# A change to a kernel

A Trainium2 kernel in raw Bass for eight cores. Each change is traced through the code before it is run; then its result is given, and at the end why.

## The inputs

From the reference program:

~~~python
D_MODEL = 2048
BATCH = 8
SEQ = 4096
DEPTH = 1
DEC_BATCH = 16
DEC_SEQ = 2048
MIX_WIDTH = D_MODEL
HEAD_DIM = 128
ATTN_WIDTH = MIX_WIDTH // 2
N_HEADS = ATTN_WIDTH // HEAD_DIM
N_KV = 2
GROUP = N_HEADS // N_KV
KV_WIDTH = N_KV * HEAD_DIM
WINDOW = 128
BLOCK = 128
ROPE_THETA = 10000.0
GMLP_WIDTH = MIX_WIDTH - ATTN_WIDTH
GMLP_HEAD_DIM = 128
N_GMLP_HEADS = GMLP_WIDTH // GMLP_HEAD_DIM
CHUNK = 128
PLE_DIM = 256
EPS = 1e-6
IN_SPLITS = (
    ATTN_WIDTH,
    ATTN_WIDTH + KV_WIDTH,
    ATTN_WIDTH + 2 * KV_WIDTH,
    2 * ATTN_WIDTH + 2 * KV_WIDTH,
    2 * ATTN_WIDTH + 2 * KV_WIDTH + GMLP_WIDTH,
    2 * ATTN_WIDTH + 2 * KV_WIDTH + 2 * GMLP_WIDTH,
)
IN_WIDTH = 2 * ATTN_WIDTH + 2 * KV_WIDTH + 3 * GMLP_WIDTH
def setup_inputs(seed: int = 0) -> dict:
    key = jax.random.key(seed)
    ks = jax.random.split(key, 16)
    f = jnp.float32
    nrm = jax.random.normal
    return {
        "x_prompt": nrm(ks[0], (BATCH, SEQ, D_MODEL), f),
        "x_sample": nrm(ks[1], (DEC_BATCH, DEC_SEQ, D_MODEL), f),
        "p_prompt": nrm(ks[2], (DEPTH, BATCH, SEQ, PLE_DIM), f),
        "p_sample": nrm(ks[3], (DEPTH, DEC_BATCH, DEC_SEQ, PLE_DIM), f),
        "pre_norm_g": 1.0 + 0.05 * nrm(ks[4], (DEPTH, D_MODEL), f),
        "w_in": nrm(ks[5], (DEPTH, D_MODEL, IN_WIDTH), f) * D_MODEL ** -0.5,
        "attn_sink": 0.5 * nrm(ks[6], (DEPTH, N_HEADS), f),
        "gmlp_ln_g": 1.0 + 0.05 * nrm(ks[7], (DEPTH, GMLP_WIDTH), f),
        "gmlp_ln_b": 0.02 * nrm(ks[8], (DEPTH, GMLP_WIDTH), f),
        "gmlp_ws": nrm(ks[9], (DEPTH, N_GMLP_HEADS, CHUNK, CHUNK), f) * CHUNK ** -0.5,
        "gmlp_bs": 1.0 + 0.05 * nrm(ks[10], (DEPTH, N_GMLP_HEADS, CHUNK), f),
        "w_out": nrm(ks[11], (DEPTH, MIX_WIDTH, D_MODEL), f) * MIX_WIDTH ** -0.5,
        "post_norm_g": 1.0 + 0.05 * nrm(ks[12], (DEPTH, D_MODEL), f),
        "w_pe": nrm(ks[13], (DEPTH, PLE_DIM, D_MODEL), f) * PLE_DIM ** -0.5,
        "w_pg": nrm(ks[14], (DEPTH, D_MODEL, D_MODEL), f) * D_MODEL ** -0.5,
    }
~~~

## The kernel

This version passes the check below. Parts that the changes do not touch are left out, as marked.

~~~python
import math
from contextlib import ExitStack
import numpy as np
import concourse.bass as bass
import concourse.mybir as mybir
from concourse.bass_utils import run_bass_kernel_spmd
F32 = mybir.dt.float32
BF16 = mybir.dt.bfloat16
AF = mybir.ActivationFunctionType
ALU = mybir.AluOpType
AX = mybir.AxisListType
D = 2048
INW = 5632
NB = 4
EPS = 1e-6
SCALE = 128.0 ** -0.5
WIN_PIECE = {"kv": 2, "q0": 0, "q1": 1, "vg0": 7, "vg1": 8, "ga0": 3, "ga1": 4, "u0": 5, "u1": 6, "gg0": 9, "gg1": 10}
class Gate:
    def __init__(self, eng):
        self.eng = eng
        self.passed = {}
    def wait_ge(self, sem, value):
        if value > self.passed.get(sem.name, 0):
            self.passed[sem.name] = value
            self.eng.wait_ge(sem, value)
def build(seqs, rows_a, rows_b):
    nc = bass.Bass("TRN2", target_bir_lowering=False)
    def din(name, shape):
        return nc.dram_tensor(name, shape, F32, kind="ExternalInput").ap()
    xin = {"a": din("xa", [rows_a, D]), "b": din("xb", [rows_b, D])}
    pin = {"a": din("pa", [rows_a, 256]), "b": din("pb", [rows_b, 256])}
    yout = {"a": nc.dram_tensor("ya", [rows_a, D], F32, kind="ExternalOutput").ap(),
            "b": nc.dram_tensor("yb", [rows_b, D], F32, kind="ExternalOutput").ap()}
# ... lines 34 to 45 left out
    win_s = nc.dram_tensor("win_s", [11, 128, 8192], BF16).ap()
    wout_s = nc.dram_tensor("wout_s", [4, 128, 8192], BF16).ap()
    wpg_s = nc.dram_tensor("wpg_s", [4, 128, 8192], BF16).ap()
    with ExitStack() as st:
        st.enter_context(nc.allow_non_contiguous_dma(reason="tiny per-partition parameter loads"))
        def sb(name, shape, dt):
            return st.enter_context(nc.sbuf_tensor("sb_" + name, shape, dt))
        def sem(name):
            return st.enter_context(nc.semaphore(name))
# ... lines 55 to 64 left out
        oT = OTt[:, :].rearrange("p (h t) -> p h t", h=8)
# ... lines 66 to 72 left out
        PT = PTt[:, 0:3072].rearrange("p (u j c) -> p u j c", u=2, j=3)
        on = PTt[:, 3072:4096].rearrange("p (u c) -> p u c", u=2)
        xrl = [x[:, :].bitcast(F32) for x in (OTt, UTt, NNt, PTt)]
        x1b = [x[:, 0:2048] for x in (OTt, UTt, NNt, PTt)]
# ... lines 77 to 82 left out
        SC = sb("SC", [128, 4, 512], F32)
# ... lines 84 to 96 left out
        wsT = sb("wsT", [128, 8, 128], BF16)
        ident = sb("ident", [128, 128], BF16)
        ones = sb("ones", [128, 128], BF16)
        maskP = sb("maskP", [128, 128], BF16)
# ... lines 101 to 109 left out
        psum = [st.enter_context(nc.psum_tensor("ps%d" % i, [128, 512], F32)) for i in range(8)]
        psb = [p[:, :].bitcast(BF16) for p in psum]
        C_SSQX, C_RX = 0, 8
        C_GSUM, C_GSSQ, C_GMEAN, C_GMSQ, C_GR = 16, 24, 28, 32, 36
        C_YSSQ, C_YT, C_YR, C_DN = 40, 56, 60, 64
        def col(c):
            return stt[:, c:c + 1]
        w_in_v = w_in.rearrange("(kc p) n -> p kc n", p=128)
        w_out_v = w_out.rearrange("(kc p) n -> p kc n", p=128)
        w_pg_v = w_pg.rearrange("(kc p) n -> p kc n", p=128)
        w_pe_v = w_pe.rearrange("(kc p) n -> p kc n", p=128)
        bank_full = [sem("bank_full%d" % i) for i in range(8)]
        bank_taken = [sem("bank_taken%d" % i) for i in range(8)]
        setup_in = sem("setup_in")
        pool_setup = sem("pool_setup")
        act_setup = sem("act_setup")
        dve_setup = sem("dve_setup")
        wr_cast = [sem("wr_cast%d" % i) for i in range(2)]
        wr_kept = [sem("wr_kept%d" % i) for i in range(2)]
        wr_in = [sem("wr_in%d" % i) for i in range(2)]
        wpe_in = sem("wpe_in")
        xh_in = [sem("xh_in%d" % i) for i in range(3)]
        xr_in = [sem("xr_in%d" % i) for i in range(4)]
        hT_in = [sem("hT_in%d" % i) for i in range(2)]
        x1T_in = [sem("x1T_in%d" % i) for i in range(4)]
        cs_in = sem("cs_in")
        p_in = sem("p_in")
        out_done = [sem("out_done%d" % i) for i in range(4)]
        x_ssq = sem("x_ssq")
        x_var = sem("x_var")
        x_rms = sem("x_rms")
        hb_done = sem("hb_done")
        rope_done = sem("rope_done")
        masked = sem("masked")
        gv_ssq = sem("gv_ssq")
        g_var = sem("g_var")
        g_rms = sem("g_rms")
        nn_done = sem("nn_done")
        sp_done = sem("sp_done")
        am_done = sem("am_done")
        y_sq = sem("y_sq")
        y_var = sem("y_var")
        y_rms = sem("y_rms")
# ... lines 153 to 160 left out
        NT = len(tiles)
        NBLK = NB * NT
        def rows(g):
            T = tiles[g // NB]
            r0 = T["row0"] + (T["b0"] + g % NB) * 128
            return T["which"], slice(r0, r0 + 128)
        ROPES, ROPE0, MASK0 = [], [0], [0]
        for t, T in enumerate(tiles):
# ... lines 169 to 171 left out
        def v_blocks(t):
            T = tiles[t]
            return ([NB * t] if T["first"] else []) + [NB * t + 1, NB * t + 2, NB * t + 3] + ([] if T["last"] else [NB * t + 4])
        def near(t, ui):
            own = NB * t + ui % NB
            lo = NB * t if tiles[t]["first"] else NB * t - 1
            hi = NB * t + 3 if tiles[t]["last"] else NB * t + 4
            return own, [s for s in (own - 1, own, own + 1) if lo <= s <= hi]
        for t in range(NT):
            MASK0.append(MASK0[-1] + sum(len(near(t, ui)[1]) - 1 for ui in range(8)))
        def masks_up_to(t, ui):
            return MASK0[t] + sum(len(near(t, u)[1]) - 1 for u in range(ui + 1))
        def kv_slot(g):
            return (g - 1) % 8
        def window(t):
            return [g for g in range(NB * t + 5, NB * t + 9) if g < NBLK]
        XROOM = {g: (g % 3 if g < 5 else ((g - 5) % 4) % 3) for g in range(NBLK)}
        XLOADS, XBEFORE = {}, {}
# ... lines 190 to 193 left out
        PIECES = []
# ... lines 195 to 200 left out
        POS = {p: n for n, p in enumerate(PIECES)}
        NPC = len(PIECES)
        PIECE_IN, KEPT = [], {}
# ... lines 204 to 212 left out
        PS = {}
        block = st.enter_context(nc.Block())
        def filled(g, key):
            bank, use = PS[key]
            g.wait_ge(bank_full[bank], use + 1)
            return bank
        def taken(g, key):
            bank, use = PS[key]
            g.wait_ge(bank_taken[bank], use + 1)
        def last_key(n):
            nm, t = PIECES[n]
            if nm == "kv":
                return ("v", t, (len(v_blocks(t)) - 1) // 2)
            if nm[:2] == "pg":
                return ("pga", t, int(nm[2]), 3)
            if nm[0] == "w" or nm[:2] == "vg":
                return (nm[:-1], t, int(nm[-1]), 3)
            return (nm[:-1], t, 4 * int(nm[-1]) + 3)
        def h_landed(g, blk):
            g.wait_ge(hT_in[blk % 2], 16 * (blk // 2 + 1))
        @block.tensor
        def _(eng):
            g = Gate(eng)
            def take(key):
                n = len(PS)
                bank, use = n % 8, n // 8
                PS[key] = (bank, use)
                g.wait_ge(bank_taken[bank], use)
                return bank
            def weights(nm, t):
                n = POS[(nm, t)]
                g.wait_ge(*PIECE_IN[n])
                return n % 2
            def mm_feat(t, key, ws, cg):
                k = take(key)
                c0 = 512 * (t % 2)
                for kc in range(16):
                    ins = eng.matmul(psum[k][:, :], lhsT=wr[:, ws, kc * 512 + cg * 128:kc * 512 + (cg + 1) * 128],
                                     rhs=hT[:, kc, c0:c0 + 512], start=(kc == 0), stop=(kc == 15))
                ins.then_inc(bank_full[k], 1)
            def att_qk(t, ui):
                n, gr = ui % NB, ui // NB
                own, js = near(t, ui)
                g.wait_ge(rope_done, ROPE0[t + 1] - 4 + 4 * gr)
                for jj, s in enumerate(js):
                    k = take(("qk", t, ui, jj))
                    c0 = 128 * kv_slot(s)
                    eng.matmul(psum[k][:, :].rearrange("p (h q) -> p h q", h=4), lhsT=kT[:, gr, c0:c0 + 128],
                               rhs=qT[:, 4 * gr:4 * gr + 4, n * 128:(n + 1) * 128],
                               start=True, stop=True).then_inc(bank_full[k], 1)
            def att_pv(t, ui):
                gr = ui // NB
                own, js = near(t, ui)
                for half in range(2):
                    k = take(("o", t, ui, half))
                    g.wait_ge(masked, masks_up_to(t, ui))
                    for jj in range(len(js)):
                        taken(g, ("qk", t, ui, jj))
                    for j in range((len(v_blocks(t)) + 1) // 2):
                        taken(g, ("v", t, j))
                    for h2 in range(2):
                        h = 2 * half + h2
                        for jj, s in enumerate(js):
                            ins = eng.matmul(psum[k][:, h2 * 129:(h2 + 1) * 129],
                                             lhsT=PT[:, ui % 2, jj, h * 128:(h + 1) * 128],
                                             rhs=vv[:, kv_slot(s), gr, 0:129],
                                             start=(jj == 0), stop=(jj == len(js) - 1))
                    ins.then_inc(bank_full[k], 1)
            def att_turn(t, ui):
                k = take(("T", t, ui))
                taken(g, ("o", t, ui, 0))
                taken(g, ("o", t, ui, 1))
                for h in range(4):
                    ins = eng.transpose(out=psb[k][:, h * 128:(h + 1) * 128], in_=on[:, ui % 2, h * 128:(h + 1) * 128],
                                        identity=ident[:, :])
                ins.then_inc(bank_full[k], 1)
            def att(t, s):
                if s % 2 == 1:
                    if 0 <= s - 5 < 16:
                        att_turn(t, (s - 5) // 2)
                    if 0 <= s - 3 < 16:
                        att_pv(t, (s - 3) // 2)
                elif s < 16:
                    att_qk(t, s // 2)
            def last_stage(t, with_att):
                for i in range(4):
                    ws = weights("pg%d" % i, t)
                    for b in range(NB):
                        if with_att:
                            att(t + 1, 4 * i + b)
                        k_a, k_b = take(("pga", t, i, b)), take(("pgb", t, i, b))
                        g.wait_ge(x1T_in[b], 16 * (t + 1))
                        for kc in range(16):
                            ins = eng.matmul(psum[k_a][:, :], lhsT=x1T[:, kc, b * 128:(b + 1) * 128],
                                             rhs=wr[:, ws, kc * 512:(kc + 1) * 512], start=(kc == 0), stop=(kc == 15))
                        ins.then_inc(bank_full[k_a], 1)
                        g.wait_ge(wpe_in, 16)
                        taken(g, ("p", t))
                        for c in range(2):
                            ins = eng.matmul(psum[k_b][:, :], lhsT=pT[:, c, b * 128:(b + 1) * 128],
                                             rhs=wpe[:, c, i * 512:(i + 1) * 512], start=(c == 0), stop=(c == 1))
                        ins.then_inc(bank_full[k_b], 1)
            g.wait_ge(dve_setup, 1)
            g.wait_ge(pool_setup, 12)
            k = take("wsT")
            for h in range(8):
                ins = eng.transpose(out=psb[k][:, h * 128:(h + 1) * 128], in_=wsb[:, h, :], identity=ident[:, :])
            ins.then_inc(bank_full[k], 1)
            for half in range(2):
                k = take(("wsum", half))
                taken(g, "wsT")
                eng.matmul(psum[k][:, :], lhsT=ones[:, :],
                           rhs=wsT[:, 4 * half:4 * half + 4, :].rearrange("p h q -> p (h q)"),
                           start=True, stop=True).then_inc(bank_full[k], 1)
            for t, T in enumerate(tiles):
                half = t % 2
# ... lines 329 to 331 left out
                h_landed(g, need)
                for gr in range(2):
                    k = take(("k", t, gr))
                    if half == 0:
                        for kc in range(16):
                            ins = eng.matmul(psum[k][:, :], lhsT=wr[:, ws, kc * 512 + gr * 128:kc * 512 + (gr + 1) * 128],
                                             rhs=hT[:, kc, 128:640], start=(kc == 0), stop=(kc == 15))
                    else:
                        for kc in range(16):
                            ins = eng.matmul(psum[k][:, 0:384], lhsT=wr[:, ws, kc * 512 + gr * 128:kc * 512 + (gr + 1) * 128],
                                             rhs=hT[:, kc, 640:1024], start=(kc == 0), stop=(kc == 15))
                        if not T["last"]:
                            for kc in range(16):
                                ins = eng.matmul(psum[k][:, 384:512],
                                                 lhsT=wr[:, ws, kc * 512 + gr * 128:kc * 512 + (gr + 1) * 128],
                                                 rhs=hT[:, kc, 0:128], start=(kc == 0), stop=(kc == 15))
                    ins.then_inc(bank_full[k], 1)
                if T["first"]:
                    k = take(("kx", t))
                    for gr in range(2):
                        for kc in range(16):
                            ins = eng.matmul(psum[k][:, gr * 128:(gr + 1) * 128],
                                             lhsT=wr[:, ws, kc * 512 + gr * 128:kc * 512 + (gr + 1) * 128],
                                             rhs=hT[:, kc, 512 * half:512 * half + 128], start=(kc == 0), stop=(kc == 15))
                    ins.then_inc(bank_full[k], 1)
                vb = v_blocks(t)
                for j in range((len(vb) + 1) // 2):
                    k = take(("v", t, j))
                    for jj, s in enumerate(vb[2 * j:2 * j + 2]):
                        c0 = 128 * (s % 8)
                        for kc in range(16):
                            ins = eng.matmul(psum[k][:, jj * 256:(jj + 1) * 256], lhsT=hT[:, kc, c0:c0 + 128],
                                             rhs=wr[:, ws, kc * 512 + 256:(kc + 1) * 512], start=(kc == 0), stop=(kc == 15))
                    ins.then_inc(bank_full[k], 1)
                for gr in range(2):
                    ws = weights("q%d" % gr, t)
# ... lines 368 to 372 left out
                for vh in range(2):
                    ws = weights("vg%d" % vh, t)
                    for b in range(NB):
# ... lines 376 to 378 left out
                        for kc in range(16):
                            ins = eng.matmul(psum[k][:, :], lhsT=hT[:, kc, c0:c0 + 128],
                                             rhs=wr[:, ws, kc * 512:(kc + 1) * 512], start=(kc == 0), stop=(kc == 15))
                        ins.then_inc(bank_full[k], 1)
                for h in range(8):
                    if h % 4 == 0:
# ... lines 385 to 387 left out
                for h in range(8):
                    if h % 4 == 0:
                        ws = weights("ga%d" % (h // 4), t)
                    att(t, s_att + 16 + h)
                    mm_feat(t, ("ga", t, h), ws, h % 4)
                    hq, b = h // 4, h % 4
                    k = take(("sp", t, h))
                    g.wait_ge(nn_done, 4 * t + b + 1)
                    for h4 in range(4):
                        hh = 4 * hq + h4
                        ins = eng.matmul(psum[k][:, h4 * 128:(h4 + 1) * 128], lhsT=nn[:, b, hh * 128:(hh + 1) * 128],
                                         rhs=wsT[:, hh, :], start=True, stop=True)
                    ins.then_inc(bank_full[k], 1)
                for h in range(8):
                    if h % 4 == 0:
                        ws = weights("gg%d" % (h // 4), t)
                    mm_feat(t, ("gg", t, h), ws, h % 4)
                for i in range(4):
                    ws = weights("w%d" % i, t)
                    for b in range(NB):
                        k = take(("w", t, i, b))
                        for fc in range(16):
                            g.wait_ge(am_done, 16 * t + fc + 1)
                            ins = eng.matmul(psum[k][:, :], lhsT=amT[:, fc, b * 128:(b + 1) * 128],
                                             rhs=wr[:, ws, fc * 512:(fc + 1) * 512], start=(fc == 0), stop=(fc == 15))
                        ins.then_inc(bank_full[k], 1)
                k = take(("p", t))
                g.wait_ge(p_in, 16 * (t + 1))
                for b in range(NB):
                    for c in range(2):
                        ins = eng.transpose(out=psb[k][:, (c * 4 + b) * 128:(c * 4 + b + 1) * 128],
                                            in_=pbb[:, b, c * 128:(c + 1) * 128], identity=ident[:, :])
                ins.then_inc(bank_full[k], 1)
            last_stage(NT - 1, False)
        @block.scalar
        def _(eng):
            g = Gate(eng)
            def out_of(key, ins):
                ins.then_inc(bank_taken[PS[key][0]], 1)
            def h_square(blk):
                r = XROOM[blk]
                g.wait_ge(xh_in[r], 16 * XLOADS[blk])
                if blk >= 2:
                    h_landed(g, blk - 2)
                if blk >= 5:
                    g.wait_ge(out_done[3], 16 * ((blk - 5) // NB))
                eng.activation(out=hb[(blk + 1) % 2], in_=ys[:, r, :], func=AF.Square,
                               accum_out=col(C_SSQX + blk % 8)).then_inc(x_ssq, 1)
            def h_turn(blk):
                g.wait_ge(hb_done, blk + 1)
                if blk >= 8:
                    filled(g, ("gg", (blk - 8) // NB, 7))
                s = blk % 8
                eng.dma_start_transpose(out=hT[:, :, s * 128:(s + 1) * 128], in_=hb[(blk + 1) % 2]).then_inc(hT_in[blk % 2], 16)
            def exps(t, ui):
                own, js = near(t, ui)
                if ui >= 2:
                    filled(g, ("o", t, ui - 2, 1))
                elif t > 0:
                    g.wait_ge(x1T_in[3], 16 * t)
                for jj in range(len(js)):
                    key = ("qk", t, ui, jj)
                    k = filled(g, key)
                    out_of(key, eng.activation(out=PT[:, ui % 2, jj, :], in_=psum[k][:, :], func=AF.Exp, scale=SCALE))
            def att(t, s):
                if s % 2 == 0 and s < 16:
                    exps(t, s // 2)
            def last_stage(t, with_att):
                g.wait_ge(x1T_in[2], 16 * (t + 1))
                for i in range(4):
                    for b in range(NB):
                        n = 4 * i + b
                        if with_att:
                            att(t + 1, n)
                        key = ("pga", t, i, b)
                        k = filled(g, key)
                        if n >= 2:
                            taken(g, ("pgb", t, (n - 2) // 4, (n - 2) % 4))
                        out_of(key, eng.activation(out=sig[:, n % 2, :], in_=psum[k][:, :], func=AF.Sigmoid))
            def x1_turn(t):
                for b in range(NB):
                    g.wait_ge(x1_done, 4 * t + b + 1)
                    eng.copy(out=x1b[b], in_=ys[:, b, :]).then_inc(x1b_done, 1)
                    g.wait_ge(x1b_done, 4 * t + b + 1)
                    filled(g, ("w", t, 3, 3))
                    eng.dma_start_transpose(out=x1T[:, :, b * 128:(b + 1) * 128], in_=x1b[b]).then_inc(x1T_in[b], 16)
            for blk in range(2):
                h_square(blk)
            g.wait_ge(setup_in, 16 * N_SETUP)
            eng.activation(out=esink[:, :], in_=esink[:, :], func=AF.Exp).then_inc(act_setup, 1)
            k = filled(g, "wsT")
            out_of("wsT", eng.copy(out=wsT[:, :, :].rearrange("p h q -> p (h q)"), in_=psb[k][:, :]))
            for blk in range(5):
                h_turn(blk)
                if blk + 2 < 5:
                    h_square(blk + 2)
            for t, T in enumerate(tiles):
                hblk = window(t)
                if t > 0:
                    x1_turn(t - 1)
                    last_stage(t - 1, True)
                    filled(g, ("pga", t - 1, 3, 3))
                s_att = 16 if t > 0 else 0
                g.wait_ge(rope_done, ROPE0[t + 1])
                for vh in range(2):
                    for b in range(NB):
                        att(t, s_att + 4 * vh + b)
                        key = ("vg", t, vh, b)
                        k = filled(g, key)
                        out_of(key, eng.activation(out=gv[:, b, vh * 512:(vh + 1) * 512], in_=psum[k][:, :],
                                                   func=AF.Gelu, accum_out=col(C_GSUM + 2 * b + vh)))
                        if vh == 1:
                            taken(g, ("vg", t, 0, b))
                            taken(g, ("vg", t, 1, b))
                            eng.activation(out=junk, in_=gv[:, b, :], func=AF.Square,
                                           accum_out=col(C_GSSQ + b)).then_inc(gv_ssq, 1)
                if t > 0:
                    g.wait_ge(x1T_in[1], 16 * t)
                for h in range(8):
                    att(t, s_att + 8 + h)
                    key = ("u", t, h)
                    k = filled(g, key)
                    out_of(key, eng.activation(out=uT[:, h, :], in_=psum[k][:, :], func=AF.Gelu))
                    if h in (1, 5) and h // 4 < len(hblk):
                        h_square(hblk[h // 4])
                    if h == 5 and hblk:
                        h_turn(hblk[0])
                for n in range(16):
                    key = (("ga", t, n) if n < 8 else ("gg", t, n - 8))
                    k = filled(g, key)
                    m = 16 * t + n
                    if m >= 2:
                        g.wait_ge(am_done, m - 1)
                    out_of(key, eng.activation(out=sg[n % 2], in_=psum[k][:, :], func=AF.Silu))
                    if n == 1 and len(hblk) > 1:
                        h_turn(hblk[1])
                    if n == 4 and len(hblk) > 2:
                        h_square(hblk[2])
                    if n == 8 and len(hblk) > 2:
                        h_turn(hblk[2])
                    if n == 10 and len(hblk) > 3:
                        h_square(hblk[3])
                g.wait_ge(am_done, 16 * t + 16)
                for i in range(4):
                    for b in range(NB):
                        n = 16 * t + 4 * i + b
                        k = filled(g, ("w", t, i, b))
                        if n >= 2:
                            g.wait_ge(y_sq, n - 1)
                        eng.activation(out=junk[:, (b % 2) * 512:(b % 2 + 1) * 512], in_=psum[k][:, :],
                                       func=AF.Square, accum_out=col(C_YSSQ + 4 * b + i)).then_inc(y_sq, 1)
                        if i == 0 and b == 1 and len(hblk) > 3:
                            h_turn(hblk[3])
                key = ("p", t)
                k = filled(g, key)
                if t > 0:
                    filled(g, ("pgb", t - 1, 3, 3))
                out_of(key, eng.copy(out=pT[:, :, :].rearrange("p c t -> p (c t)"), in_=psb[k][:, :]))
            x1_turn(NT - 1)
            last_stage(NT - 1, False)
        @block.vector
        def _(eng):
            g = Gate(eng)
            steps = [0]
            def out_of(key, ins):
                ins.then_inc(bank_taken[PS[key][0]], 1)
            def step(ins):
                ins.then_inc(dve_step, 1)
                steps[0] += 1
            def after_step():
                g.wait_ge(dve_step, steps[0])
            def h_var(blk):
                c = C_RX + blk % 8
                g.wait_ge(x_ssq, blk + 1)
                eng.tensor_scalar(out=col(c), in0=col(C_SSQX + blk % 8), scalar1=1.0 / D, scalar2=EPS,
                                  op0=ALU.mult, op1=ALU.add).then_inc(x_var, 1)
            def h_mul(blk):
                g.wait_ge(x_rms, blk + 1)
                eng.scalar_tensor_tensor(out=hb[(blk + 1) % 2], in0=ys[:, XROOM[blk], :], scalar=col(C_RX + blk % 8),
                                         in1=preg[:, :], op0=ALU.mult, op1=ALU.mult).then_inc(hb_done, 1)
            def rope(t, r):
                key = ROPES[t][r]
                n = ROPE0[t] + r
                i = n % 2
                k = filled(g, key)
                if n >= 2:
                    g.wait_ge(rope_done, n - 1)
# ... lines 575 to 577 left out
                    table = lambda ap, lo, hi: ap[lo:hi, 0:128].unsqueeze(1).to_broadcast([hi - lo, 2, 128])
                else:
                    w = 384 if key[0] == "k" and tiles[t]["last"] else 512
                    c0 = 128 if key[0] == "k" else 0
                    view = lambda ap, lo, hi: ap[lo:hi, 0:w]
                    table = lambda ap, lo, hi: ap[lo:hi, c0:c0 + w]
                eng.tensor_tensor(out=view(ropeA[i], 0, 128), in0=view(psum[k], 0, 128), in1=table(cos, 0, 128), op=ALU.mult)
                eng.tensor_tensor(out=view(ropeB[i], 0, 64), in0=view(psum[k], 64, 128), in1=table(sin, 64, 128), op=ALU.mult)
                out_of(key, eng.tensor_tensor(out=view(ropeB[i], 64, 128), in0=view(psum[k], 0, 64),
                                              in1=table(sin, 0, 64), op=ALU.mult))
            def att_norm(t, ui):
                gr = ui // NB
                o = []
                for half in range(2):
                    k = filled(g, ("o", t, ui, half))
                    o.append(psum[k][:, 0:258].rearrange("p (h c) -> p h c", c=129))
                c = C_DN + 4 * (ui % 2)
                if ui >= 2:
                    filled(g, ("T", t, ui - 2))
                elif t > 0:
                    g.wait_ge(x1T_in[3], 16 * t)
                for half in range(2):
                    step(eng.tensor_tensor(out=stt[:, c + 2 * half:c + 2 * half + 2].unsqueeze(2), in0=o[half][:, :, 128:129],
                                           in1=esink[:, 4 * gr + 2 * half:4 * gr + 2 * half + 2].unsqueeze(2), op=ALU.add))
                after_step()
                step(eng.reciprocal(out=stt[:, c:c + 4], in_=stt[:, c:c + 4]))
                after_step()
                for half in range(2):
                    out_of(("o", t, ui, half),
                           eng.tensor_tensor(out=on[:, ui % 2, half * 256:(half + 1) * 256].rearrange("p (h c) -> p h c", h=2),
                                             in0=o[half][:, :, 0:128],
                                             in1=stt[:, c + 2 * half:c + 2 * half + 2].unsqueeze(2).to_broadcast([128, 2, 128]),
                                             op=ALU.mult))
            def att_out(t, ui):
                gr, n = ui // NB, ui % NB
                key = ("T", t, ui)
                k = filled(g, key)
                if t > 0:
                    g.wait_ge(x1T_in[0], 16 * t)
                out_of(key, eng.tensor_copy(out=oT[:, 4 * gr:4 * gr + 4, n * 128:(n + 1) * 128],
                                            in_=psb[k][:, 0:512].rearrange("p (h q) -> p h q", h=4)))
            def att(t, s):
                if s % 2 == 1:
                    if 0 <= s - 5 < 16:
                        att_out(t, (s - 5) // 2)
                    if 0 <= s - 3 < 16:
                        att_norm(t, (s - 3) // 2)
            def x1(t, b):
                g.wait_ge(y_rms, 4 * t + b + 1)
                g.wait_ge(xr_in[b], 16 * (t + 1))
                for i in range(4):
                    taken(g, ("w", t, i, b))
                eng.scalar_tensor_tensor(out=ys[:, b, :], in0=ys[:, b, :], scalar=col(C_YR + b), in1=xrl[b],
                                         op0=ALU.mult, op1=ALU.add).then_inc(x1_done, 1)
            def last_stage(t, with_att):
                for i in range(4):
                    for b in range(NB):
                        n = 4 * i + b
                        if with_att:
                            att(t + 1, n)
                        key = ("pgb", t, i, b)
                        k = filled(g, key)
                        taken(g, ("pga", t, i, b))
                        out_of(key, eng.tensor_tensor(out=tmp2[:, n % 2, :], in0=psum[k][:, :], in1=sig[:, n % 2, :],
                                                      op=ALU.mult))
                        taken(g, key)
                        g.wait_ge(x1b_done, 4 * t + 4)
                        eng.tensor_tensor(out=ys[:, b, i * 512:(i + 1) * 512], in0=ys[:, b, i * 512:(i + 1) * 512],
                                          in1=tmp2[:, n % 2, :], op=ALU.add).then_inc(y_out, 1)
# ... lines 647 to 654 left out
            for half in range(2):
                key = ("wsum", half)
                k = filled(g, key)
                for h4 in range(4):
                    h = 4 * half + h4
                    ins = eng.scalar_tensor_tensor(out=Bias[:, h, :], in0=psum[k][:, h4 * 128:(h4 + 1) * 128],
                                                   scalar=lnb[:, h:h + 1], in1=bs_bc[:, h * 128:(h + 1) * 128],
                                                   op0=ALU.mult, op1=ALU.add)
                out_of(key, ins)
            g.wait_ge(act_setup, 1)
            for t, T in enumerate(tiles):
                hblk = window(t)
                n_k = len(ROPES[t]) - 8
                taken(g, ("wsum", 1))
                g.wait_ge(am_done, 16 * t)
                for r in range(n_k):
                    rope(t, r)
                vb = v_blocks(t)
                for j in range((len(vb) + 1) // 2):
                    key = ("v", t, j)
                    k = filled(g, key)
                    for jj, s in enumerate(vb[2 * j:2 * j + 2]):
                        ins = eng.tensor_copy(out=vv[:, kv_slot(s), :, 0:128],
                                              in_=psum[k][:, jj * 256:(jj + 1) * 256].rearrange("p (g c) -> p g c", g=2))
                    out_of(key, ins)
                for r in range(n_k, n_k + 8):
                    rope(t, r)
                if t > 0:
                    last_stage(t - 1, True)
                s_att = 16 if t > 0 else 0
                for s in range(s_att, s_att + 8):
                    att(t, s)
                gs = stt[:, C_GSUM:C_GSUM + 8].rearrange("p (b t) -> p b t", t=2)
                mean = stt[:, C_GMEAN:C_GMEAN + 4]
# ... lines 689 to 701 left out
                for h in range(8):
                    att(t, s_att + 8 + h)
                    if h == 0:
                        g.wait_ge(g_rms, t + 1)
                    if h < NB:
                        eng.tensor_scalar(out=nn[:, h, :], in0=gv[:, h, :], scalar1=stt[:, C_GMEAN + h:C_GMEAN + h + 1],
                                          scalar2=stt[:, C_GR + h:C_GR + h + 1],
                                          op0=ALU.subtract, op1=ALU.mult).then_inc(nn_done, 1)
                    if h in (2, 6) and h // 4 < len(hblk):
                        h_var(hblk[h // 4])
                    if h in (3, 7) and h // 4 < len(hblk):
                        h_mul(hblk[h // 4])
                g.wait_ge(rope_done, ROPE0[t + 1])
                g.wait_ge(nn_done, 4 * t + 4)
                for n in range(16):
                    if n < 8:
                        att(t, s_att + 16 + n)
                        taken(g, ("ga", t, n))
                        for ui in range(4 * (n // 4), 4 * (n // 4) + 4):
                            taken(g, ("T", t, ui))
                        eng.tensor_tensor(out=amT[:, n, :], in0=oT[:, n, :], in1=sg[n % 2], op=ALU.mult).then_inc(am_done, 1)
                        hq, b = n // 4, n % 4
                        key = ("sp", t, n)
                        k = filled(g, key)
                        if n >= 2:
                            g.wait_ge(sp_done, 8 * t + n - 1)
                        for h4 in range(4):
                            hh = 4 * hq + h4
                            ins = eng.scalar_tensor_tensor(out=tmpA[n % 2][:, h4 * 128:(h4 + 1) * 128],
                                                           in0=psum[k][:, h4 * 128:(h4 + 1) * 128], scalar=lng[:, hh:hh + 1],
                                                           in1=Bias[:, hh, :], op0=ALU.mult, op1=ALU.add)
                        out_of(key, ins)
                        taken(g, key)
                        for h4 in range(4):
                            taken(g, ("u", t, 4 * hq + h4))
                        ublk = uT[:, 4 * hq:4 * hq + 4, b * 128:(b + 1) * 128]
                        eng.tensor_tensor(out=ublk, in0=tmpA[n % 2].rearrange("p (h q) -> p h q", h=4), in1=ublk,
                                          op=ALU.mult).then_inc(sp_done, 1)
                    else:
                        taken(g, ("gg", t, n - 8))
                        g.wait_ge(sp_done, 8 * t + 4 * ((n - 8) // 4) + 4)
                        eng.tensor_tensor(out=amT[:, n, :], in0=uT[:, n - 8, :], in1=sg[n % 2], op=ALU.mult).then_inc(am_done, 1)
                    if n == 5 and len(hblk) > 2:
                        h_var(hblk[2])
                    if n == 6 and len(hblk) > 2:
                        h_mul(hblk[2])
                    if n == 11 and len(hblk) > 3:
                        h_var(hblk[3])
                    if n == 12 and len(hblk) > 3:
                        h_mul(hblk[3])
                if hblk:
                    g.wait_ge(hb_done, hblk[-1] + 1)
                for i in range(4):
                    for b in range(NB):
                        key = ("w", t, i, b)
                        k = filled(g, key)
                        g.wait_ge(y_sq, 16 * t + 4 * i + b + 1)
                        if t > 0:
                            g.wait_ge(out_done[b], 16 * t)
                        if b == 3 and i < 2 and len(hblk) > 2:
                            h_landed(g, hblk[2])
                        if b == 3 and i >= 2 and len(hblk) > 3:
                            h_landed(g, hblk[3])
                        out_of(key, eng.tensor_tensor(out=ys[:, b, i * 512:(i + 1) * 512], in0=psum[k][:, :],
                                                      in1=postg[:, i * 512:(i + 1) * 512], op=ALU.mult))
                        if i == 3:
# ... lines 768 to 776 left out
        def _(eng):
            g = Gate(eng)
            n_setup = [0]
            def setup(ins):
                ins.then_inc(pool_setup, 1)
                n_setup[0] += 1
                g.wait_ge(pool_setup, n_setup[0])
# ... lines 784 to 796 left out
            def h_rms(blk):
                c = C_RX + blk % 8
                g.wait_ge(x_var, blk + 1)
                eng.tensor_tensor(out=col(c), in0=col(c), in1=mhalf[:, 0:1], op=ALU.pow).then_inc(x_rms, 1)
# ... lines 801 to 817 left out
            def masks(t, ui):
                own, js = near(t, ui)
                for jj, s in enumerate(js):
                    if s != own:
                        m = maskP if s < own else maskN
                        taken(g, ("qk", t, ui, jj))
                        pv = PT[:, ui % 2, jj, :].rearrange("p (h q) -> p h q", h=4)
                        eng.tensor_tensor(out=pv, in0=pv, in1=m[:, :].unsqueeze(1).to_broadcast([128, 4, 128]),
                                          op=ALU.mult).then_inc(masked, 1)
# ... lines 827 to 838 left out
            for n, (nm, t) in enumerate(PIECES):
# ... lines 840 to 872 left out
                if nm == "gg1":
                    filled(g, ("qk", t, 7, len(near(t, 7)[1]) - 1))
                    T = tiles[t]
# ... lines 876 to 886 left out
        def _(eng):
            g = Gate(eng)
            def load_cs(t):
                if t > 0:
                    taken(g, ("q", t - 1, 7))
                c0 = tiles[t]["b0"] * 128
                eng.dma_start(out=cos[:, :], in_=cs_d[0, :, c0:c0 + 640]).then_inc(cs_in, 16)
                eng.dma_start(out=sin[:, :], in_=cs_d[1, :, c0:c0 + 640]).then_inc(cs_in, 16)
            def load_xh(blk):
                r = XROOM[blk]
                if XBEFORE[blk] is not None:
                    g.wait_ge(hb_done, XBEFORE[blk] + 1)
                if blk >= 5:
                    g.wait_ge(out_done[r], 16 * ((blk - 5) // NB))
                which, rs = rows(blk)
                eng.dma_start(out=ys[:, r, :], in_=xin[which][rs, :]).then_inc(xh_in[r], 16)
            def keep_piece(n):
                nm, t = PIECES[n]
                if nm in WIN_PIECE:
                    dst = win_s[WIN_PIECE[nm], :, :]
                else:
                    dst = wout_s[int(nm[1]), :, :] if nm[0] == "w" else wpg_s[int(nm[2]), :, :]
                g.wait_ge(*PIECE_IN[n])
                eng.dma_start(out=dst, in_=wr[:, n % 2, :]).then_inc(wr_kept[n % 2], 16)
            def load_piece(n):
                nm, t = PIECES[n]
                if nm in WIN_PIECE:
                    src = win_s[WIN_PIECE[nm], :, :]
                else:
                    src = wout_s[int(nm[1]), :, :] if nm[0] == "w" else wpg_s[int(nm[2]), :, :]
                filled(g, last_key(n - 2))
                if PIECES[n - 2][1] == 0:
                    g.wait_ge(*KEPT[PIECES[n - 2][0]])
                g.wait_ge(*KEPT[nm])
                eng.dma_start(out=wr[:, n % 2, :], in_=src).then_inc(wr_in[n % 2], 16)
# ... lines 922 to 936 left out
            for n, (nm, t) in enumerate(PIECES):
                hblk = window(t)
                if t == 0:
                    keep_piece(n)
                if n + 1 < NPC and PIECES[n + 1][1] > 0:
                    load_piece(n + 1)
                if nm == "vg0":
                    for blk in hblk[0:3]:
                        load_xh(blk)
                    if t + 1 < NT:
                        load_cs(t + 1)
                if nm == "ga0" and len(hblk) > 3:
                    load_xh(hblk[3])
                if nm == "w0":
                    for b in range(NB):
                        if b == 0:
                            g.wait_ge(am_done, 16 * t + 8)
                        if b == 1:
                            g.wait_ge(am_done, 16 * t + 16)
                        if b == 2:
                            filled(g, ("sp", t, 7))
                        if b == 3:
                            filled(g, ("T", t, 7))
                        which, rs = rows(NB * t + b)
                        eng.dma_start(out=xrl[b], in_=xin[which][rs, :]).then_inc(xr_in[b], 16)
                if nm == "pg3":
                    for b in range(NB):
                        g.wait_ge(y_out, 16 * t + 12 + b + 1)
                        which, rs = rows(NB * t + b)
                        eng.dma_start(out=yout[which][rs, :], in_=ys[:, b, :]).then_inc(out_done[b], 16)
            for b in range(NB):
                g.wait_ge(out_done[b], 16 * NT)
    return nc
N_SETUP = 21
def _cs_table():
    inv = 1.0 / (10000.0 ** (np.arange(0, 128, 2, dtype=np.float32) / np.float32(128)))
    ang = np.arange(4096 + 128, dtype=np.float32)[:, None] * inv[None, :].astype(np.float32)
    cos, sin = np.cos(ang).astype(np.float32).T, np.sin(ang).astype(np.float32).T
    return np.ascontiguousarray(np.stack([np.concatenate([cos, cos]), np.concatenate([sin, -sin])]))
_NC_CACHE = {}
def _weights_map(pre_norm_g, w_in, attn_sink, gmlp_ln_g, gmlp_ln_b, gmlp_ws, gmlp_bs, w_out, post_norm_g, w_pe, w_pg):
    c = np.ascontiguousarray
    return {
        "w_in": c(w_in[0]), "w_out": c(w_out[0]), "w_pg": c(w_pg[0]), "w_pe": c(w_pe[0]),
        "pre_g": c(pre_norm_g[0:1]), "post_g": c(post_norm_g[0:1]), "sink": c(attn_sink[0:1]),
        "ln_g": c(gmlp_ln_g[0:1]), "ln_b": c(gmlp_ln_b[0:1]), "ws": c(gmlp_ws[0]),
        "bs": c(gmlp_bs[0].reshape(1, 1024)), "cs": _cs_table(),
    }
# ... lines 985 to 992 left out
    key = "full"
    if key not in _NC_CACHE:
# ... lines 995 to 1009 left out
~~~

## The check

Each version is built for the chip and then run in the instruction-level simulator with its race detector on. The run must end, and the outputs must be finite and agree with the reference within bounds. A version can fail by a data race, a semaphore race, a deadlock, NaN or inf, wrong values, a read of memory that it has not written, or a refusal by the build. The simulator fills memory that was never written with NaN and refuses most reads of bytes that still belong to an earlier tile. The race detector takes semaphore waits and drains, with what follows from them, as order. Queue order serves between TensorE's matmuls and transposes, except in the row-tile case below; on another engine it does not order a compute instruction's write after an earlier compute instruction's read, whatever the distance. It also counts as data races, when nothing orders them, two engines on one PSUM bank and 32-partition quadrant, reads included; two matmuls from different row tiles of one tiling mode into one bank and quadrant; and two Pool instructions in which different Q7 cores both read or both write the same 16 partitions, the cores being counted from each operand's start partition. A wait on an engine's compute instruction covers its earlier compute instructions. Most reads of SBUF or PSUM bytes last written under another tensor's name are refused, padding included.

## Change 1, to the kernel above

~~~diff
--- before.py
+++ after.py
@@ -131,6 +131,7 @@
         xh_in = [sem("xh_in%d" % i) for i in range(3)]
         xr_in = [sem("xr_in%d" % i) for i in range(4)]
         hT_in = [sem("hT_in%d" % i) for i in range(2)]
+        oT_in = [sem("oT_in%d" % i) for i in range(2)]
         x1T_in = [sem("x1T_in%d" % i) for i in range(4)]
         cs_in = sem("cs_in")
         p_in = sem("p_in")
@@ -228,6 +229,8 @@
             if nm[0] == "w" or nm[:2] == "vg":
                 return (nm[:-1], t, int(nm[-1]), 3)
             return (nm[:-1], t, 4 * int(nm[-1]) + 3)
+        def o_turned(g, t, ui):
+            g.wait_ge(oT_in[ui % 2], 16 * (4 * t + ui // 2 + 1))
         def h_landed(g, blk):
             g.wait_ge(hT_in[blk % 2], 16 * (blk // 2 + 1))
         @block.tensor
@@ -278,18 +281,8 @@
                                              rhs=vv[:, kv_slot(s), gr, 0:129],
                                              start=(jj == 0), stop=(jj == len(js) - 1))
                     ins.then_inc(bank_full[k], 1)
-            def att_turn(t, ui):
-                k = take(("T", t, ui))
-                taken(g, ("o", t, ui, 0))
-                taken(g, ("o", t, ui, 1))
-                for h in range(4):
-                    ins = eng.transpose(out=psb[k][:, h * 128:(h + 1) * 128], in_=on[:, ui % 2, h * 128:(h + 1) * 128],
-                                        identity=ident[:, :])
-                ins.then_inc(bank_full[k], 1)
             def att(t, s):
                 if s % 2 == 1:
-                    if 0 <= s - 5 < 16:
-                        att_turn(t, (s - 5) // 2)
                     if 0 <= s - 3 < 16:
                         att_pv(t, (s - 3) // 2)
                 elif s < 16:
@@ -449,9 +442,20 @@
                     key = ("qk", t, ui, jj)
                     k = filled(g, key)
                     out_of(key, eng.activation(out=PT[:, ui % 2, jj, :], in_=psum[k][:, :], func=AF.Exp, scale=SCALE))
+            def att_turn(t, ui):
+                gr, n = ui // NB, ui % NB
+                taken(g, ("o", t, ui, 0))
+                taken(g, ("o", t, ui, 1))
+                if t > 0:
+                    g.wait_ge(x1T_in[0], 16 * t)
+                    g.wait_ge(am_done, 16 * t)
+                eng.dma_start_transpose(out=oT[:, 4 * gr:4 * gr + 4, n * 128:(n + 1) * 128],
+                                        in_=on[:, ui % 2, :]).then_inc(oT_in[ui % 2], 16)
             def att(t, s):
                 if s % 2 == 0 and s < 16:
                     exps(t, s // 2)
+                if s % 2 == 1 and 0 <= s - 5 < 16:
+                    att_turn(t, (s - 5) // 2)
             def last_stage(t, with_att):
                 g.wait_ge(x1T_in[2], 16 * (t + 1))
                 for i in range(4):
@@ -512,6 +516,8 @@
                         h_square(hblk[h // 4])
                     if h == 5 and hblk:
                         h_turn(hblk[0])
+                for s in range(s_att + 16, s_att + 24):
+                    att(t, s)
                 for n in range(16):
                     key = (("ga", t, n) if n < 8 else ("gg", t, n - 8))
                     k = filled(g, key)
@@ -593,7 +599,7 @@
                     o.append(psum[k][:, 0:258].rearrange("p (h c) -> p h c", c=129))
                 c = C_DN + 4 * (ui % 2)
                 if ui >= 2:
-                    filled(g, ("T", t, ui - 2))
+                    o_turned(g, t, ui - 2)
                 elif t > 0:
                     g.wait_ge(x1T_in[3], 16 * t)
                 for half in range(2):
@@ -608,18 +614,8 @@
                                              in0=o[half][:, :, 0:128],
                                              in1=stt[:, c + 2 * half:c + 2 * half + 2].unsqueeze(2).to_broadcast([128, 2, 128]),
                                              op=ALU.mult))
-            def att_out(t, ui):
-                gr, n = ui // NB, ui % NB
-                key = ("T", t, ui)
-                k = filled(g, key)
-                if t > 0:
-                    g.wait_ge(x1T_in[0], 16 * t)
-                out_of(key, eng.tensor_copy(out=oT[:, 4 * gr:4 * gr + 4, n * 128:(n + 1) * 128],
-                                            in_=psb[k][:, 0:512].rearrange("p (h q) -> p h q", h=4)))
             def att(t, s):
                 if s % 2 == 1:
-                    if 0 <= s - 5 < 16:
-                        att_out(t, (s - 5) // 2)
                     if 0 <= s - 3 < 16:
                         att_norm(t, (s - 3) // 2)
             def x1(t, b):
@@ -718,7 +714,7 @@
                         att(t, s_att + 16 + n)
                         taken(g, ("ga", t, n))
                         for ui in range(4 * (n // 4), 4 * (n // 4) + 4):
-                            taken(g, ("T", t, ui))
+                            o_turned(g, t, ui)
                         eng.tensor_tensor(out=amT[:, n, :], in0=oT[:, n, :], in1=sg[n % 2], op=ALU.mult).then_inc(am_done, 1)
                         hq, b = n // 4, n % 4
                         key = ("sp", t, n)
@@ -956,7 +952,8 @@
                         if b == 2:
                             filled(g, ("sp", t, 7))
                         if b == 3:
-                            filled(g, ("T", t, 7))
+                            o_turned(g, t, 6)
+                            o_turned(g, t, 7)
                         which, rs = rows(NB * t + b)
                         eng.dma_start(out=xrl[b], in_=xin[which][rs, :]).then_inc(xr_in[b], 16)
                 if nm == "pg3":
~~~

### Trace

1. The hunks, in order.
 - Two semaphores `oT_in[0..1]` are added.
 - Helper `o_turned` waits for `oT_in[ui % 2]` at `16 * (4 * t + ui // 2 + 1)`.
 - The TensorE `att_turn` (key `("T", t, ui)`, one PSUM bank per use, two `taken` waits) goes away.
 - ScalarE gets an `att_turn` that issues a DMA transpose from `on[:, ui % 2, :]` to `oT`. It is called from ScalarE's `att` at odd `s`, with `ui = (s - 5) // 2`.
 - ScalarE gets a loop `for s in range(s_att + 16, s_att + 24): att(t, s)` between the `u` loop and the `ga`/`gg` loop.
 - `att_norm` waits for `o_turned(g, t, ui - 2)` in place of the filled `T` bank.
 - VectorE's `att_out` goes away, with its `filled` and its `x1T_in[0]` wait.
 - The `amT` multiply waits for `o_turned` in place of `taken(T)`.
 - The load into `xrl[3]` waits for `o_turned` 6 and 7 in place of `filled(T, 7)`.

2. Operands of the new DMA. `on[:, ui % 2, :]` is [128, 512] bf16 in SBUF, and the output slice of `oT` is [128, 4, 128] bf16 in SBUF. The existing `h_turn` has the same form with 2048 columns into [128, 16, 128]. The Trainium skill's page on DMA asks for a HWDGE issuer, a 2-byte dtype, an SBUF destination, a partition count that is a multiple of 16 and 32-byte alignment. ScalarE issues it. The slices of `on` begin at element 3072 or 3584 of `PTt`, that is byte 6144 or 7168, and the `oT` offsets are multiples of 256 bytes. The operands are legal.

3. Do two transposing streams overlap? The DMA page warns that transposes on different streams corrupt each other. The printed transposes are `h_turn`, `x1_turn` and the new one, all issued from ScalarE, so they are one stream.

4. Semaphore values. For t=0, ui=0 and 1 bring their semaphores to 16, ui=2 and 3 to 32, ui=6 and 7 to 64. For t=1, ui=0 expects 16 * (4 + 0 + 1) = 80. Can two increments of one semaphore be in flight together? The turn of ui=2 follows `taken(g, ("o", t, 2, half))`, signalled by `att_norm(t, 2)`, which first waits for `o_turned(g, t, 0)`. Across tiles, VectorE waits for ui 4..7 at n=4..7 before the next tile's `att_norm`. No two overlap.

5. Reuse of `on` and `oT`. For ui >= 2, `att_norm` waits for the full count of the transpose that read the same half of `on`. For ui 0 and 1 with t > 0 the `x1T_in[3]` wait remains. Writes of `oT` with t > 0 wait for `x1T_in[0]` (old `x1b[0]` read) and for `am_done` at 16 * t (last tile's reads of `oT`). The `xrl[0]` load waits for `am_done` at 16 * t + 8, which VectorE reaches only after all eight `o_turned` waits. The `xrl[3]` load waits for turns 6 and 7, and earlier reads follow by the chain through `att_norm`. Each access here has its wait.

6. Removed PSUM key. `last_key` names `v`, `pga`, `w`, `vg` and feature keys, never `T`. The remaining printed uses of `("T", ...)` are all replaced. The bank numbering shifts consistently because `PS` counts the `take` calls.

7. Does the new ScalarE wait always have a producer that can run? ScalarE is now blocked in its own program order at each turn, until VectorE has run `att_norm` for the same ui. First trips, t=0, `s_att = 0`:
 - ScalarE s=5, in the `vg` loop at vh=1, b=1, turns ui=0. VectorE runs `att_norm(0, 0)` at s=3 in `for s in range(s_att, s_att + 8)`, which needs `o` from TensorE and nothing later from ScalarE. It runs.
 - ScalarE s=7 turns ui=1; its norm is at VectorE s=5. It runs.
 - In the `u` loop, h=1 is s=9 (ui=2, norm at s=7). At h=3, 5 and 7 the turns are of ui=3, 4 and 5, with norms at s=9, 11 and 13. VectorE's own waits there include `g_rms` (after the `vg` loop), and `x_ssq` from ScalarE's `h_square` at h=1 and 5. The h=1 square precedes VectorE's h=2 `h_var`. The h=5 square follows the s=13 turn, whose norm is at VectorE s=11, that is h=3, before VectorE's h=6. These close.

8. The last trips for t=0, in the added loop s=16..23. Odd s with s - 5 < 16 gives two turns.
 - s=17: ui=6. Its norm is at VectorE s=15, that is h=7 of the h loop, which precedes the n loop. It runs.
 - s=19: ui=7. `taken(g, ("o", t, 7, 0))` and `taken(g, ("o", t, 7, 1))` need `att_norm(0, 7)`, which VectorE calls at s=17. With `s_att = 0` that is `att(t, s_att + 16 + n)` at n=1 of the n loop.

9. Can VectorE reach n=1 while ScalarE stands at s=19? VectorE n=0 first runs `att(t, 16)`, which does nothing, and then `taken(g, ("ga", t, 0))`. That bank is released by ScalarE's `out_of(key, eng.activation(out=sg[n % 2], ... func=AF.Silu))` at n=0 of its own `for n in range(16)`. In the new text that loop starts only after the added loop ends. So ScalarE at s=19 waits for VectorE n=1, and VectorE at n=0 waits for ScalarE's first Silu, which stands behind s=19.

10. Does anything break that cycle? Could `Gate` skip one of the waits? For a value above 0, it skips only when the engine has already waited for the same or a higher value of that semaphore. TensorE takes `("o", 0, 7, half)` in its `ga` loop at h=1, after `("ga", 0, 0)`. ScalarE's earlier `taken` calls are for `vg` banks and older `o` banks. VectorE's earlier ones concern `wsum`. None names a later use of these banks. TensorE cannot supply the release either: `bank_taken` for `o` is incremented by VectorE and for `ga` by ScalarE. The Trainium skill states that each engine has its own instruction stream, and that the queues of ScalarE and VectorE are strict FIFO, so neither engine can run the later instruction first. The old code had no such cycle, since VectorE itself issued `att_out` and ScalarE went straight to Silu.

11. Later tiles, for completeness. With t > 0, `s_att = 16`; the added loop covers s=32..39 and does nothing. Turns 0..5 fall in `last_stage` and turns 6 and 7 in the `vg` loop at s=17 and 19, where VectorE runs its norms without needing a later ScalarE instruction. Tile 0 alone is affected, but every core runs it first.

12. Lines in the middle of TensorE's `vg` and `u` loops are left out; the `ga` loop, where `att` for s=17 stands, is printed, so the cycle rests on printed lines.

13. Weighing: operands, semaphore counts and buffer reuse close. The circular wait in tile 0 between ScalarE s=19 and VectorE n=0 occurs on every schedule. The run should stop there, with ScalarE waiting for the ui=7 `o` bank and VectorE for the first `ga` bank, before any output is written.

Verdict before the run: it deadlocks (chance of passing: 2 in 100).

### Result

The version deadlocked.

~~~text
DeadlockException: Deadlock detected!
simulate(): machine quiescent with 5 timeline(s) still parked — deadlock:
  Core 0: DVE waits for ACT, ACT waits for DVE.
  Core 0: DVE is stuck at I-31512 (EventSemaphore, just before kernel.py:718): bank_taken5 (Sem113) is 8 and must be >= 9. ACT I-26593 (Activation, kernel.py:527) would add 1, but comes 4 instructions after I-26589, where ACT is stuck; 272 more instructions would add to it.
  Core 0: ACT is stuck at I-26589 (EventSemaphore, just before kernel.py:452): bank_taken7 (Sem115) is 8 and must be >= 9. DVE I-31532 (TensorTensor, kernel.py:613) would add 1, but comes 20 instructions after I-31512, where DVE is stuck; 272 more instructions would add to it.
  Core 0: SP is stuck at I-39721 (EventSemaphore, just before kernel.py:906): wr_cast1 (Sem121) is 64 and must be >= 80. PL I-38551 (DMACopy, kernel.py:792) would add 16, but comes 2 instructions after I-38549, where PL is stuck; 4 more instructions would add to it.
  Core 0: PL is stuck at I-38549 (EventSemaphore, just before kernel.py:792): bank_full5 (Sem105) is 9 and must be >= 10. PE I-864 (Matmult, kernel.py:253) would add 1, but comes 16 instructions after I-848, where PE is stuck; 271 more instructions would add to it.
  Core 0: PE is stuck at I-848 (EventSemaphore, just before kernel.py:253): bank_taken5 (Sem113) is 8 and must be >= 9. ACT I-26593 (Activation, kernel.py:527) would add 1, but comes 4 instructions after I-26589, where ACT is stuck; 272 more instructions would add to it.
~~~

## Trying a fix

Steps 8 to 10 found this fault: ACT, stuck at line 452 on bank_taken7 >= 9, is the s=19 turn awaiting ui=7's norm; DVE at 718 on bank_taken5 >= 9 awaits the first `ga` Silu. The turns belong inside ScalarE's `n` loop, paced like VectorE's.

~~~diff
--- before.py
+++ after.py
@@ -517,7 +517,7 @@
                     if h == 5 and hblk:
                         h_turn(hblk[0])
-                for s in range(s_att + 16, s_att + 24):
-                    att(t, s)
                 for n in range(16):
+                    if n < 8:
+                        att(t, s_att + 16 + n)
                     key = (("ga", t, n) if n < 8 else ("gg", t, n - 8))
                     k = filled(g, key)
~~~

The ui=7 turn now stands at ScalarE n=3, after Silus 0 to 2, and its norm at VectorE n=1 needs only Silu 0. VectorE first needs that turn at n=4, after ScalarE n=3. The am_done wait there already asked for VectorE n=1, so no new cycle appears. Counts are unchanged. The remaining risk is a race that the deadlock hid, over oT or the halves of on; the printed waits cover both, but some aliases are left out. Chance of passing: 86 in 100.

The patched version passed the check.

The run confirms the cure on the simulator; a chip was not tried. Every turn stays a DMA transpose on ScalarE, so no part of the change is given up. At n=3 ScalarE's `g.wait_ge(am_done, m - 1)` already asked for VectorE's n=1, as the forecast says, so the ui=7 turn adds no later point of VectorE to wait for.

## Why change 1 failed

An engine that runs in order may wait only for work that its partner can reach without a result standing behind that wait. Before the change ScalarE's `att` did nothing at odd s, so in tile 0 ScalarE had no wait ahead of its first Silu that needed `att_norm(0, 7)`.

The Trainium skill calls both queues strict FIFO and names unsatisfiable semaphore waits as a cause of hangs, so a chip would be expected to hang too (not run).

The trace in hindsight. The forecast was right. Steps 9 and 10 decided it and hold: one sets VectorE's n=0 against ScalarE's s=19, the other closes the escape through `Gate`.

Step 7's list of VectorE's waits leaves out those of `att_norm` on `o_turned(g, t, ui - 2)`; they close too, since ScalarE turns ui - 2 at s = 2 * ui + 1 and the norm stands at s = 2 * ui + 3. Step 11's claim that later tiles do not share the cycle fits the patched version, where the added call does nothing for t > 0. The operands, counts and buffer reuse of steps 2 to 5 are unchanged there, and that version passed. Step 10's statement on earlier `taken` calls covers printed lines only; the message shows that neither wait was skipped.

To carry over. When work that waits on another engine moves into a loop ahead of an existing loop, check for each trip whether its producer stands behind a result that the later loop releases, and check the first tile separately where its step offset differs.
